# Modulated transformer block with windowed attention, pooling mix and squared-ReLU MLP

A Trainium2 kernel in Tile, and a series of changes to it. Each change is traced through the code, then its result is given.

The kernel splits the float32 matmul operands of its projections into a high and a low F32R part, and `three` sums three products of these parts in PSUM; the large projections are built from named block products such as `P1` to `P7`. Attention walks 32 units of head pair and column block through a software pipeline of N + 4 steps: in one step `scores` and `exps` serve one unit, and `share`, `turn`, `values` and `weighed` each serve a different earlier one. The second MLP projection calls `group` for each of NG = 8 pairs of hidden blocks, accumulating into four banks, one per token tile; `group` runs the two 64-row halves of the array side by side and separates its phases by Pool nops with manual dependencies. Tile supplies the semaphores and the slots of each tag, while `in_order` chains the instructions of the named engines in the order in which the code writes them.

## The inputs

The reference program's inputs, by name, type and shape:

~~~text
x: float32 [1, 1024, 1024]
c: float32 [1, 1024]
ctx: float32 [1, 256, 1024]
c_ctx: float32 [1024]
w_mod: float32 [1, 1024, 6144]
b_mod: float32 [1, 6144]
g_pre_mix: float32 [1, 1024]
g_post_mix: float32 [1, 1024]
g_pre_mlp: float32 [1, 1024]
g_post_mlp: float32 [1, 1024]
w_in: float32 [1, 1024, 2048]
pool_w: float32 [1, 4, 128, 128]
pool_scale: float32 [1, 512]
rpb: float32 [1, 8, 15, 31]
w_out: float32 [1, 1024, 1024]
w_mlp_in: float32 [1, 1024, 4096]
w_mlp_out: float32 [1, 4096, 1024]
~~~

## The kernel

This version passes the check below. Parts that the changes do not touch are left out, as marked.

~~~python
from contextlib import ExitStack, contextmanager
from itertools import chain, islice
import numpy as np
import concourse.bass as bass
import concourse.tile as tile
from concourse import mybir
from concourse.masks import make_identity
from concourse._compat import with_exitstack
F32 = mybir.dt.float32
F32R = mybir.dt.float32r
AF = mybir.ActivationFunctionType
ALU = mybir.AluOpType
PSUM = bass.MemoryType.PSUM
DRAM = bass.MemoryType.DRAM
P = 128
D = 1024
KT = D // P
SEQ = 1024
NT = SEQ // P
CTX = 256
GW = 64
NH = 8
HD = 64
KH, KW = 8, 16
ROWS = SEQ // GW
DFF = 4096
EPS = 1e-6
WINDOWS = (2, 4, 8, 16)
BIG = 3.0e38
QR, QC = 16, 8
NM = GW // QC
NLOC = 3 * P
NKEY = NLOC + CTX
TR, TC = 31, 31
ULEN = QR * TC - 7
# ... lines 36 to 64 left out
def hybrid_block(ctx, tc, x, ctx_in, w_mod, b_mod, gp1, gp2, w_in, pool_w, rpb, w_out, w1, w2, vectors,
# ... lines 66 to 68 left out
    const = ctx.enter_context(tc.tile_pool(name="const", bufs=1))
    wraw = ctx.enter_context(tc.tile_pool(name="wraw", bufs=4))
    whl = ctx.enter_context(tc.tile_pool(name="whl", bufs=8))
    act = ctx.enter_context(tc.tile_pool(name="act", bufs=33))
    small = ctx.enter_context(tc.tile_pool(name="small", bufs=1))
    dram = ctx.enter_context(tc.tile_pool(name="dram", bufs=1, space=DRAM))
    def cst(name, shape, dt=F32):
        return const.tile(shape, dt, tag=name, name=name)
    def sm(name, n, bufs=1):
        return small.tile([P, n], F32, tag=name.split("_")[0], name=name, bufs=bufs)
    def page(name, dt=F32):
        return act.tile([P, 1024], dt, tag="pg", name=name)
    @contextmanager
    def in_order(*engines):
# ... lines 83 to 87 left out
        for i in block.bb.instructions[n:]:
            if i.engine in engines:
                if i.engine in last:
                    tc.add_manual_dep(i, last[i.engine].name,
# ... lines 92 to 102 left out
    def mean_square(junk, src, ms):
        nc.scalar.activation(junk, src, AF.Square, scale=D ** -0.5, accum_out=ms)
    def rsqrt_of(name, ms, more=None):
        v = sm(f"v{name}", 1, 4)
        if more is None:
# ... lines 108 to 113 left out
    def high_part(src, hi, factor=1.0):
        if factor == 1.0:
            nc.scalar.copy(hi, src)
        else:
            nc.scalar.activation(hi, src, AF.Copy, scale=factor)
    def low_part(src, hi, lo, factor=1.0):
        if factor == 1.0:
            nc.vector.tensor_tensor(lo, src, hi.bitcast(F32), sub)
        else:
            nc.vector.scalar_tensor_tensor(lo, src, factor, hi.bitcast(F32), mul, sub)
    def split(src, hi, lo, factor=1.0):
        high_part(src, hi, factor)
        low_part(src, hi, lo, factor)
    behind, stepwise = [], []
    def caught_up():
        now, behind[:] = behind[:], []
        for f in now:
            f()
# ... lines 132 to 138 left out
    def load(name, src):
        raw = wraw.tile([P, 1024], F32, tag="raw", name=f"{name}w")
        nc.sync.dma_start(raw.rearrange("p (a b) -> p a b", b=src.shape[-1]), src)
        return raw
    def high_low(name, raw, factor=1.0):
        hi = whl.tile([P, 1024], F32R, tag="hl", name=f"{name}h")
        lo = whl.tile([P, 1024], F32R, tag="hl", name=f"{name}l")
        split(raw, hi, lo, factor)
        return hi, lo
    def add_to(to, more):
        nc.gpsimd.dma_start(to, more, accum_op=add)
    def pair(w, kk, c0, n):
        return w[2 * kk * P : (2 * kk + 2) * P, c0 : c0 + n].rearrange("(a p) f -> p a f", p=P)
    def wk(w, k, lo, c, n):
        return w[k // 2][lo][:, (k % 2) * 512 + c : (k % 2) * 512 + c + n]
    def three(ps, ahi, alo, bhi, blo, first, last, more=False):
        nc.tensor.matmul(ps, ahi, bhi, start=first, stop=False, skip_group_check=more)
        nc.tensor.matmul(ps, ahi, blo, start=False, stop=False, skip_group_check=more)
        nc.tensor.matmul(ps, alo, bhi, start=False, stop=last, skip_group_check=more)
    def modulated(tmp, name, src, scale, shift, hi, lo, n, on_act=False, kept=None):
        h = tmp.tile([P, 512], F32, tag="t", name=f"{name}t", bufs=7)[:, :n] if kept is None else kept
# ... lines 160 to 166 left out
    def mod_begin(name, c, alloc):
        acc = alloc(f"acc{name}")
        nc.gpsimd.memset(acc, 0.0)
        nc.gpsimd.dma_start(acc[0:1, :], b_mod[c * D : (c + 1) * D].rearrange("(o d) -> o d", o=1))
        return acc
    def mod_part(name, c, k):
        return load(f"wm{name}_{k}", w_mod[k * P : (k + 1) * P, c * D : (c + 1) * D])
    def mod_add(acc, w, sT, k):
        nc.vector.scalar_tensor_tensor(acc, w, sT[:, k : k + 1], acc, mul, add)
# ... lines 176 to 187 left out
    def mod_gain(gp, g, queue):
        quarters = gp.rearrange("(c o f) -> c o f", c=4, o=1)
        for c in range(4):
            queue.dma_start(g[32 * c : 32 * c + 32, :], quarters[c].to_broadcast([32, 256]))
        return g
    def mod_gate(name, acc, g, bank):
        nc.vector.tensor_tensor(acc[:, :256], mod_sums_of(name, acc, bank), g, mul)
    def mod_out(name, acc):
        gates[name] = dram.tile([1, D], F32, tag=f"g{name}", name=f"g{name}")
        for c in range(4):
            nc.gpsimd.dma_start(gates[name][:, c * 256 : (c + 1) * 256], acc[32 * c : 32 * c + 1, :256])
    gates = {}
    def gate_page(name):
        g = page(f"G{name}")
        nc.sync.dma_start(g, gates[name].to_broadcast([P, D]))
        return g
    ps_t = ctx.enter_context(tc.tile_pool(name="ps_t", bufs=2, space=PSUM))
    def lasting(name):
        return ps_t.tile([P, 512], F32, tag="T", name=name)
    sx = cst("sx", [P, KT])
    a2, s2 = cst("a2", [P, KT]), cst("s2", [P, KT])
    with tc.tile_pool(name="ps1", bufs=6, space=PSUM) as ps1, tc.tile_pool(name="tmp1", bufs=3) as tmp:
        def bank(name):
            if name[:2] == "pm" or name in ("pxt1_0", "pxt0_2", "pxt1_7", "pct2", "pct3"):
                return lasting(name)
            return ps1.tile([P, 512], F32, tag="mm", name=name)
        def once(name, shape):
            return tmp.tile(shape, F32, tag=name, name=name, bufs=1)
        ET = mybir.EngineType
# ... lines 217 to 222 left out
        def token_tile(name, src):
            t = page(name)
            nc.sync.dma_start(t, src)
            return t
        def mod_load(q, kh, w):
            src = w_mod[:, w * D + q * 256 : w * D + (q + 1) * 256].rearrange("(h k p) f -> h p k f", p=P, h=2)
            t = page(f"wm{q}_{kh}_{w}")
            nc.sync.dma_start(t.rearrange("p (k f) -> p k f", k=4), src[kh])
            return t
# ... lines 232 to 254 left out
        def normalised(name, t):
            nc.vector.tensor_scalar_mul(t, t, inverse[name])
        xT = [None] * KT
        def spare(ps, n):
            for _ in range(n):
                nc.tensor.transpose(ps, ident, ident)
        def turned(pts, ns, ks):
            for k in ks:
                for n in ns:
                    nc.tensor.transpose(pts[k][:, (n % 4) * P : (n % 4 + 1) * P], xn[n][:, k * P : (k + 1) * P], ident)
        def by_bands(copy, h, ks):
            for k in ks:
                if xT[k] is None:
# ... lines 268 to 312 left out
        def mod_kept(q, pm):
            mr = tmp.tile([P, 256], F32, tag="mrow", name=f"mrow{q}", bufs=2)
            nc.scalar.copy(mr, pm[:, :256])
            return mr
# ... lines 317 to 356 left out
        def latents(q):
            for b in range(2):
                for k in (2 * q, 2 * q + 1):
                    latent(b, k)
        wu0h, wu0l = (whl.tile([P, 1024], F32R, tag="hl", name=f"wu0{n}") for n in "hl")
# ... lines 362 to 399 left out
        def in_weights(name, raw, kk):
            return high_low(f"{name}{kk}", raw[kk], 1.0 if kk < 2 else -1.0)
# ... lines 402 to 407 left out
        def stored_sum(name, place, a, b):
            stored[name] = dram.tile([P, 4, 512], F32, tag=f"tok{name}", name=f"tok{name}")
# ... lines 410 to 413 left out
        column = {"K": 1024, "Q": 512}
        def weight_block(n, of):
            rows, c0 = (int(n[1]) - 1) * 512, column[of] + (int(n[2]) - 1) * 256
            return w_in[rows : rows + 512, c0 : c0 + 256].rearrange("(a p) f -> p a f", p=P)
        combined = {(n, of): dram.tile([P, 5, 256], F32, tag=f"w{of}{n}", name=f"w{of}{n}")[:, :4]
                    for n in ("T1", "T2", "T3", "T4") for of in "KQ"}
        def combined_copy(n, block):
            for of in "KQ":
                nc.sync.dma_start(combined[n, of], weight_block(block, of))
        def combined_more(n, block):
            for of in "KQ":
                add_to(combined[n, of], combined[block, of] if (block, of) in combined else weight_block(block, of))
# ... lines 426 to 486 left out
        kept_row = dram.tile([P, D], F32, tag="row", name="row")
# ... lines 488 to 495 left out
        def column_sums(name, acc, to, bank):
            nc.scalar.copy(acc[:, :256], mod_sums_of(name, acc, bank))
            mod_out(name, acc)
            nc.gpsimd.dma_start(to, gates[name].rearrange("o (k p) -> p (o k)", p=P))
# ... lines 500 to 502 left out
        def token_group(ps, w, hk):
            for k in range(KT):
                hi, lo = hk(k)
                three(ps, hi, lo, wk(w, k, 0, 0, 512), wk(w, k, 1, 0, 512), k == 0, k == KT - 1)
        ctx_tok = lambda i: lambda k: (hc[k][0][:, i * P : (i + 1) * P], hc[k][1][:, i * P : (i + 1) * P])
        lat_tok = lambda b, i: lambda k: (hx[b][k][:, i * P : (i + 1) * P], hx[b][k][:, 512 + i * P : 512 + (i + 1) * P])
        pwh, pwl = (tmp.tile([P, 512], F32R, tag=f"pw{n}", name=f"pw{n}", bufs=1) for n in "hl")
        dT = []
        def pooled(g, up):
# ... lines 512 to 521 left out
            ed = tmp.tile([P, 16], F32, tag="ed", name=f"ed{g}", bufs=2)
# ... lines 523 to 540 left out
        def difference(g):
            differences[g] = pooled(g, up[g]).rearrange("p (r m c) -> p m r c", r=QR, m=NM)
# ... lines 543 to 553 left out
        def context_kept(j):
            nc.scalar.copy(kc[:, j], pkc[j][:, :CTX])
            nc.vector.tensor_tensor(kc[:, j], kc[:, j], pkc[j][:, CTX:], add)
# ... lines 557 to 581 left out
        def pool_mixed(g):
            mp = mix["A11"][g] = wraw.tile([P, 1024], F32R, tag="raw", name=f"mix0_{g}")
            split(pools[g][:, :512], mp[:, :512], mp[:, 512:], -1.0)
# ... lines 585 to 609 left out
        def token_raw(name):
            raw = [tmp.tile([P, 512], F32, tag="t", name=f"{name}r{i}", bufs=7) for i in range(4)]
# ... lines 612 to 624 left out
        def pair_load(i):
            n, of = pairs[i]
            raws[i] = load(f"w{of}{n}", combined[n, of] if (n, of) in combined else weight_block(n, of))
        def pair_split(i):
            n, of = pairs[i]
            scale = 1.0 if of == "K" else -HD ** -0.5
            weights[n, of] = high_low(f"w{of}{n}", raws.pop(i), scale if n == "B11" else -scale)
        rows = [("sc", 4, k) for k in range(4, KT)] + [("a", 2, k) for k in range(KT)]
        def row_load(i):
            raws[rows[i]] = mod_part(*rows[i])
# ... lines 635 to 645 left out
        def fetch(n=1):
            for get, _, i in islice(loads, n):
                get(i)
        def use(step):
            for _, put, i in islice(uses, len(plan[step + 1]) if step + 1 < len(plan) else 0):
                put(i)
                fetch()
        def seventh(ps, j, a, w, begin):
            hi, lo = w
            for k in range(4):
# ... lines 656 to 688 left out
        def mask_page():
            mskp = page("msk")[:, : 2 * NLOC]
            nc.sync.dma_start(mskp, mask)
            msk.append(mskp.rearrange("p (a i r c) -> p a i r c", a=2, i=3, r=QR))
        def tables(j):
# ... lines 694 to 697 left out
            u = wraw.tile([P, 1024], F32, tag="raw", name="U0w") if j == 0 else page(f"U{j}")
# ... lines 699 to 713 left out
        query = lambda j, b: by_tile(qT[j][b])[:, :, ::-1]
        def result(of, j, b):
            if of == "K":
                if kT[j] is None:
# ... lines 718 to 724 left out
        operand = {"P1": ("A11", "B11"), "P2": ("A12", "B21"), "P6": ("S2", "T2"), "P5": ("S1", "T1"), "P3": ("S4", "B22"),
                   "P7": ("S3", "T3"), "P4": ("A22", "T4")}
        def kept_product(name, of, j, src):
            out = lambda i, b: result(of, i + j, b)
            if of == "Q":
                src = by_tile(src)
            if name == "P1":
                nc.scalar.copy(out(0, 1), src)
            elif name == "P2":
                nc.scalar.copy(out(0, 0), src)
            elif name == "P6":
                nc.vector.tensor_tensor(out(0, 1), src, out(0, 1), add)
# ... lines 737 to 742 left out
            else:
                nc.vector.tensor_tensor(out(0, 1), src, out(0, 1), sub)
        def half_product(name, of, j, banks):
            a, w = operand[name]
            seventh(banks[j], j, a, weights[w, of], name not in ("P2", "P3", "P4"))
        products = [(n, of) for n in ("P1", "P2", "P6", "P5", "P3") for of in "KQ"] + [("P7", "K"), ("P4", "K")]
        pool_order.__exit__(None, None, None)
        with in_order(ET.PE, ET.Pool, ET.Activation, ET.DVE, ET.SP) as pooling:
            banks = {of: [bank(f"p{of}{j}") for j in range(2)] for of in "KQ"}
            use(-1)
            for step, (n, of, j) in enumerate([(n, of, j) for n, of in products for j in range(2)]):
                half_product(n, of, j, banks[of])
                use(step)
                if step in (5, 9, 17):
# ... lines 757 to 768 left out
                if step in (21, 22):
                    for g in range(2):
                        pool_mixed(2 * (step - 21) + g)
                kept_product(n, of, j, banks[of][j])
    with (
        tc.tile_pool(name="ps_s", bufs=2, space=PSUM) as ps_s,
        tc.tile_pool(name="ps_o", bufs=1, space=PSUM) as ps_o,
        tc.tile_pool(name="att", bufs=1) as att,
    ):
        bank = lasting
        units = [(j, m) for j in range(4) for m in range(NM)]
        probs, least, sums, shares, turns, turned, fifths, heads = {}, {}, {}, {}, {}, {}, {}, {}
        pa, pz = (ps_o.tile([P, 512], F32, tag=n, name=n) for n in ("pa", "pz"))
        sides = (pa[:, 256:448], pz[:, :192])
        def scores(i):
            j, m = units[i]
            inner = 0 < m < NM - 1
            n = NKEY if inner else 4 * P
            o = 1 if m == 0 else 0
            q = qT[j][m // 4]
            cols = slice((m % 4) * P, (m % 4 + 1) * P)
            heads = [slice(e * HD, (e + 1) * HD) for e in range(2)]
            S = [ps_s.tile([P, 1024], F32, tag="S", name=f"S{j}_{m}_{e}") for e in range(2)]
            if inner:
                parts = ((128, kT[j][:, (m - 1) * P : (m + 2) * P]), (512, kc[:, j, :]))
            else:
                parts = ((0, kc[:, j, :]), (256, kT[j][:, (m + o - 1) * P : (m + o + 1) * P]))
            for c0, keys in parts:
                for e, hs in enumerate(heads):
                    nc.tensor.matmul(S[e][:, c0 : c0 + keys.shape[1]], q[hs, cols], keys[hs], start=True, stop=True)
            halves = lambda a: a.rearrange("p (a b) -> p a b", a=2)
            for e in range(2):
                t = tabs[j % 2][e]
                sp = att.tile([P, NKEY], F32, tag="sp", name=f"sp{j}_{m}_{e}", bufs=6)[:, :n]
                if inner:
                    s, bt, to = S[e][:, 128:768], t[:, :NKEY], sp
                else:
                    s, to = halves(S[e][:, 0:512]), halves(sp)
                    if o:
                        bt = halves(t[:, 2 * P : 8 * P])[:, :, P:]
                    else:
                        bt = halves(t[:, NLOC : NLOC + 512])
                nm = sm(f"nm_{i}_{e}", 1, 6)
                nc.vector.tensor_tensor_reduce(out=to, in0=s, in1=bt, scale=1.0, scalar=BIG, op0=add, op1=ALU.min,
                                               accum_out=nm)
                probs[i, e] = sp
                least[i, e] = nm
        def exps(i, e):
            if e == 0:
                sums[i] = sm(f"su_{i}", 2, 4)
            sp = probs[i, e]
            nc.scalar.activation(sp, sp, AF.Exp, bias=least[i, e], scale=-1.0, accum_out=sums[i][:, e : e + 1])
        def share(i):
            ri = sm(f"ri_{i}", 2, 2)
            nc.vector.reciprocal(ri, sums[i])
            shares[i] = att.tile([P, P], F32, tag="ri", name=f"rb{i}", bufs=2)
            nc.vector.tensor_copy(shares[i].rearrange("p (e t) -> p e t", e=2),
                                  ri.rearrange("p (e o) -> p e o", o=1).to_broadcast([P, 2, HD]))
        def turn(i):
            inner = 0 < units[i][1] < NM - 1
            t = [bank(f"T{i}_{h}") for h in range(2)]
            turned[i] = t
            halves = [slice(h * HD, (h + 1) * HD) for h in range(2)]
            def both(to, src):
                for h, hs in enumerate(halves):
                    nc.tensor.transpose(to(h), src(hs), ident[hs, hs])
            both(lambda h: sides[h][:, :HD], lambda hs: shares[i][hs])
            for e in range(2 if inner else 0):
                both(lambda h: sides[h][:, (e + 1) * HD : (e + 2) * HD], lambda hs: probs[i, e][hs, 4 * P : 5 * P])
            for c in range(4):
                for e in range(2):
                    o = (4 * e + c) * HD
                    both(lambda h: t[h][:, o : o + HD], lambda hs: probs[i, e][hs, c * P : (c + 1) * P])
        def fifth_kept(i):
            n = (3 if 0 < units[i][1] < NM - 1 else 1) * HD
            fifths[i] = att.tile([P, 384], F32, tag="px", name=f"px{i}", bufs=4).rearrange("p (h t) -> p h t", h=2)
            for h in range(2):
                nc.scalar.copy(fifths[i][:, h, :n], sides[h][:, :n])
        def turn_kept(i, h, copy):
            if h == 0:
                turns[i] = page(f"pt{i}").rearrange("p (e i t) -> p e i t", e=2, i=4)
            copy(turns[i].rearrange("p e i t -> p (e i) t")[:, :, h * HD : (h + 1) * HD],
                 turned[i][h].rearrange("p (a t) -> p a t", a=8))
        def values(i):
            j, m = units[i]
            vc = [vcp[:, 0:512], vcp[:, 512:1024]]
            if 0 < m < NM - 1:
                vs = vb[m - 1 : m + 2] + vc
            else:
                o = 1 if m == 0 else 0
                vs = vc + vb[m + o - 1 : m + o + 1]
            cols = slice((i % 2) * P, (i % 2 + 1) * P)
            for c, v in enumerate(vs):
                for e in range(2):
                    f = (2 * j + e) * HD
                    nc.tensor.matmul(pa[e * HD : (e + 1) * HD, cols], v[:, f : f + HD],
                                     turns[i][:, e, c] if c < 4 else fifths[i][:, :, (e + 1) * HD : (e + 2) * HD],
                                     start=(c == 0), stop=(c == len(vs) - 1))
        def weighed(i):
            j, m = units[i]
            if m == 0:
                heads[j] = page(f"f{j}")
            to = heads[j].rearrange("p (m h t) -> p m h t", h=2, t=HD)[:, m, ::-1, ::-1]
            nc.vector.tensor_tensor(to, pa[:, (i % 2) * P : (i % 2 + 1) * P].rearrange("p (h t) -> p h t", h=2),
                                    fifths[i][:, :, :HD], mul)
        N = len(units)
        kks = (0, 1, 2, 3)
        raw_o, wo = {}, {}
        LOADS, HALVES = (8, 16, 26, 28), (12, 14, 20, 22, 32, 33, 33, 34)
        lows = []
        def high(src, hi, lo):
            nc.scalar.copy(hi, src)
            lows.append(lambda: nc.vector.tensor_tensor(lo, src, hi.bitcast(F32), sub))
        def low():
            while lows:
                lows.pop(0)()
        def mixed_split(j):
            mp = mix["A12"][j] = page(f"mix0_{4 + j}", F32R)
            high(heads[j][:, :512], mp[:, :512], mp[:, 512:])
        def weight_split(n):
            kk, cs = kks[n // 2], slice(n % 2 * 512, n % 2 * 512 + 512)
            if n % 2 == 0:
                wo[kk] = [whl.tile([P, 1024], F32R, tag="hl", name=f"wo0_{kk}{x}") for x in "hl"]
            hi, lo = wo[kk]
            high(raw_o[0, kk][:, cs], hi[:, cs], lo[:, cs])
        def weight_load(h, kk):
            raw_o[h, kk] = page(f"wor{h}_{kk}")
            nc.sync.dma_start(raw_o[h, kk].rearrange("p (a f) -> p a f", a=2), pair(w_out, kk, h * 512, 512))
        ssm = [sm(f"ssm{h}", NT) for h in range(2)]
        mp1 = {}
        def out_sums(ps, a, w, t, begin):
            for k in range(4):
                mp = mix[a][k]
                three(ps, mp[:, t * P : (t + 1) * P], mp[:, 512 + t * P : 512 + (t + 1) * P],
                      wk(w, k, 0, 0, 512), wk(w, k, 1, 0, 512), begin and k == 0, k == 3, more=not begin)
        def out_kept(h, t, ps, jk):
            hs = slice(h * 512, (h + 1) * 512)
            if t not in mp1:
                mp1[t] = page(f"mp1_{t}")
            mean_square(jk, ps, ssm[h][:, t : t + 1])
            nc.vector.tensor_tensor(mp1[t][:, hs], ps, G1[:, hs], mul)
        def out_operand(name, k, src):
            mp = mix[name][k] = page(f"{name}_{k}", F32R)
            split(src, mp[:, :512], mp[:, 512:])
        def halves_of(name):
            both = [page(f"{name}{i}") for i in range(2)]
            return [both[t // 2][:, (t % 2) * 512 : (t % 2) * 512 + 512] for t in range(4)]
        both = [page(f"ss{i}") for i in range(2)]
        sa2 = [both[k // 2][:, (k % 2) * 512 : (k % 2) * 512 + 512] for k in range(4)]
        s3, s1a = [p[:, :512] for p in pools], [p[:, 512:] for p in pools]
        def out_load(name, row, col, pool=None):
            raw = page(name) if pool is None else pool.tile([P, 1024], F32, tag="raw", name=name)
            nc.sync.dma_start(halved(raw), out_block(row, col))
            return raw
        halved = lambda t: t.rearrange("p (a f) -> p a f", a=2)
        out_block = lambda kk, col: pair(w_out, kk, col * 512, 512)
        first_pool = in_order(ET.Pool)
        first_pool.__enter__()
        last_queries = [bank(f"pqv{j}") for j in range(2)]
        with in_order(ET.PE, ET.Activation, ET.DVE, ET.SP) as projected:
            def last_query(n, j):
                half_product(n, "Q", j, last_queries)
                kept_product(n, "Q", j, last_queries[j])
            for j in range(2):
                last_query("P7", j)
            for i in range(N + 4):
# ... lines 935 to 946 left out
                if i > 3:
                    weighed(i - 4)
                    if i % 8 == 3:
                        j = i // 8 - 1
                        add_to(s1a[j], heads[j][:, 512:])
                        add_to(sa2[j], heads[j][:, 512:])
                rest_of_bank = lambda name: pz[:, 256:]
                if i == 0:
                    gain = mod_gain(gp1, att.tile([P, 256], F32, tag="gp", name="gpa"), nc.sync)
                if i == 4:
                    mod_gate("a", accs["a"], gain, rest_of_bank)
                    mod_out("a", accs["a"])
                    accs["sh"] = page("accsh2")
                    nc.sync.dma_start(accs["sh"], kept_row)
                if i == 5:
                    column_sums("sc", accs["sc"], scale2, rest_of_bank)
# ... lines 963 to 968 left out
                if i in (5, 6):
                    for k in (2 * i - 10, 2 * i - 9):
                        nc.sync.dma_start(sa2[k], s3[k])
                if 8 < i < N and i % 8 == 7:
                    j = i // 8 - 1
                    add_to(heads[j][:, :512], sa2[j])
                low()
                if i > 0 and i % 8 == 0:
                    mixed_split(i // 8 - 1)
                for n, at in enumerate(HALVES):
                    if at == i:
                        weight_split(n)
                if i < N:
                    scores(i)
                else:
# ... lines 984 to 986 left out
                    if t % 2 == 0:
                        xs = ps_s.tile([P, 1024], F32, tag="S", name=f"pox{t}")
                        x += [xs[:, :512], xs[:, 512:]]
                    out_sums(x[t], "A11", wo, t, True)
                    nc.scalar.copy(s1[t], x[t])
                if 1 < i <= N + 1:
                    turn(i - 2)
                    fifth_kept(i - 2)
                if i < N:
                    exps(i, 0)
                if 1 < i <= N + 1:
                    turn_kept(i - 2, 0, nc.scalar.copy)
                if i < N:
                    exps(i, 1)
                if 1 < i <= N + 1:
                    turn_kept(i - 2, 1, nc.vector.tensor_copy)
                if i < 2:
                    last_query("P4", i)
                if 0 < i <= N:
                    share(i - 1)
                if 2 < i <= N + 2:
                    values(i - 3)
                if i > N:
                    out_operand("S1", i - N - 1, s1a[i - N - 1])
            low()
            for t in range(4):
                out_sums(x[t], "A12", [wo[2], wo[3]], t, False)
            t2 = [out_load(f"to2_{kk}w", kk, 1, wraw) for kk in (2, 3)]
# ... lines 1015 to 1024 left out
            junk = lambda t: att.tile([P, NKEY], F32, tag="sp", name=f"jo0_{t}", bufs=6)[:, :512]
# ... lines 1026 to 1034 left out
    with tc.tile_pool(name="ps2", bufs=6, space=PSUM) as ps2:
      def bank(name):
          if name[:3] == "phv" or name in ("poz_0", "poz_1") or name[:2] in ("px", "py") and name[-2:] in ("_3", "_7"):
              return lasting(name)
          return ps2.tile([P, 512], F32, tag="mm", name=name)
      with ExitStack() as tmp2:
        tmp = tmp2.enter_context(tc.tile_pool(name="tmp2", bufs=4))
        out_weights = lambda name, raw: [high_low(f"{name}_{i}", r) for i, r in enumerate(raw)]
        def out_junk(h, t):
            return tmp.tile([P, 512], F32, tag="t", name=f"jo{h}_{t}")
        def out_less(h, t, a, b):
            c = tmp.tile([P, 512], F32, tag="z", name=f"co{h}_{t}", bufs=7)
            nc.vector.tensor_tensor(c, a, b, sub)
            return c
        def out_square(h, t, c):
            mean_square(out_junk(h, t), c, ssm[h][:, t : t + 1])
        def out_gated(h, t, c):
            if t not in mp1:
                mp1[t] = page(f"mp1_{t}")
            hs = slice(h * 512, (h + 1) * 512)
            nc.vector.tensor_tensor(mp1[t][:, hs], c, G1[:, hs], mul)
        def out_bank_sums(name, a, w):
            ps = [bank(f"{name}_{t}") for t in range(4)]
            for t in range(4):
                out_sums(ps[t], a, w, t, True)
            return ps
        x1d = [dram.tile([P, D], F32, tag=f"x1_{t}", name=f"x1_{t}") for t in range(NT)]
        rows, root = {}, {}
        def row_load(t):
            rows[t] = page(f"xr{t}")
            nc.sync.dma_start(rows[t], xg[t])
        def row_root(t):
            root[t] = rsqrt_of(f"m_{t}", ssm[0][:, t : t + 1], ssm[1][:, t : t + 1])
# ... lines 1068 to 1073 left out
        def row_squared(t):
            root[t] = sm(f"sx_{t}", 1, 4)
            mean_square(mp1[t], rows[t], root[t])
        def row_second(t):
            root[t] = rsqrt_of(f"n_{t}", root[t])
        def row_scaled(t):
            nc.vector.tensor_scalar_mul(mp1[t], rows[t], root[t])
# ... lines 1081 to 1140 left out
        def transposed(b, kp):
# ... lines 1142 to 1148 left out
            return pts
        def normal_pair(b, kp, pts, both=True):
            f = page(f"nf{b}_{kp}")
            a, d = (less_a2, less_s2) if b == (kp < 2) else (a2, s2)
# ... lines 1153 to 1160 left out
        def token_part(name, kp, f):
            hi, lo = page(f"th{name}_{kp}", F32R), page(f"tl{name}_{kp}", F32R)
            step_split(f, hi, lo)
            tok[name, kp] = hi, lo
        def pair_made(kp, pts):
            plain[0, kp] = normal_pair(0, kp, pts)
            token_part("B11" if kp < 2 else "B21", kp % 2, plain[0, kp])
        def first_less(t):
            c[t, 0] = out_less(0, t, v[t - 4], u2[t - 4])
        def gate_steps(h, t):
            src = c[t] if h else c[t, 0]
            out_square(h, t, src)
            out_gated(h, t, src)
# ... lines 1174 to 1232 left out
        def second_half():
            nf = dict((kp, normal_pair(1, kp, transposed(1, kp), kp % 2 == 0)) for kp in (0, 2, 1, 3))
            return [nf[0], nf[1]], [nf[2], nf[3]]
# ... lines 1236 to 1251 left out
        NF = DFF // P
        NPAIR = NF // 2
        EARLY, SPILLED = 10, 6
        hidd = {n: [dram.tile([P, 1024], F32, tag=f"hd{n}_{g}", name=f"hd{n}_{g}") for g in range(NPAIR // 2)]
                for n in ("A11", "A12", "A22", "S1", "S2", "S3", "S4")}
        s1d = [dram.tile([P, 512], F32, tag=f"s1_{p}", name=f"s1_{p}") for p in range(SPILLED)]
        NG = NPAIR // 2
        blocks = lambda v: v.rearrange("p (a f) -> p a f", a=4)
        def weight_parts(p, which):
# ... lines 1261 to 1268 left out
            def combined(n, x, y, op):
                made[n] = blocks(tmp.tile([P, 512], F32, tag="t", name=f"{n}_{p}"))
                nc.vector.tensor_tensor(made[n], x, y, op)
            for n in which:
# ... lines 1273 to 1281 left out
                w = whl.tile([P, 1024], F32R, tag="hl", name=f"wp{n}_{p}")
                step_split(src, blocks(w[:, :512]), blocks(w[:, 512:]), -1.0 if n in ("A12", "A22") else 1.0)
                yield w
        def product(ps, w, name, begin):
            for k in range(4):
                hi, lo = (t[:, (k % 2) * 512 : (k % 2) * 512 + 512] for t in tok[name, k // 2])
                three(ps, w[:, k * P : (k + 1) * P], w[:, 512 + k * P : 512 + (k + 1) * P], hi, lo,
                      begin and k == 0, k == 3, more=not begin)
        def part(name):
            return tmp.tile([P, 512], F32, tag="z", name=name, bufs=7)
        def squared(src, r):
            nc.scalar.activation(r, src, AF.Relu)
            nc.scalar.activation(r, r, AF.Square)
        def kept(name, p):
            return hidd[name][p // 2][:, (p % 2) * 512 : (p % 2) * 512 + 512]
        later, fixed = [], []
        def flush():
            now, later[:] = later[:], []
            for f in now:
                f()
# ... lines 1302 to 1306 left out
        def keep(name, p, src):
            nc.scalar.dma_start(kept(name, p), src)
# ... lines 1309 to 1314 left out
        def sequence():
            for p in range(NPAIR):
                yield from weight_parts(p, ("S2", "S1", "S3", "S4", "A22") if p < EARLY else
                                        ("A11", "S2", "S1", "S3", "A12", "S4", "A22"))
        coming_parts, ready = chain(early_sequence(), sequence()), []
        def more():
            ready.extend(islice(coming_parts, 1))
        def step(ps, name, begin):
            more()
            product(ps, ready.pop(0), name, begin)
            flush()
# ... lines 1326 to 1335 left out
        def first_sum(p):
            x = bank(f"phx{p}")
            step(x, "B11", True)
            return x, first_kept(p, x)
# ... lines 1340 to 1343 left out
                def square():
                    nc.vector.tensor_tensor(r11, r11, r11, mul)
                    behind.append(lambda: keep("A11", p, r11))
# ... lines 1347 to 1351 left out
        def second_sum(p, x):
            step(x, "B21", False)
            return second_kept(p, x)
# ... lines 1355 to 1361 left out
        def combine_last(p, r12, sa, sb):
            nc.vector.tensor_tensor(sb[:, 512:], r12, sa[:, 512:], sub)
            defer(keep, "S4", p, sb[:, 512:])
        spilled = []
        def reload(p):
            spilled.append(part(f"u2_{p}"))
            nc.sync.dma_start(spilled[-1], s1d[p])
# ... lines 1369 to 1426 left out
        def columns(raw, i, h, g):
            nc.sync.dma_start(raw.rearrange("p (a f) -> p a f", a=2), w2v[i][:, 2 * g : 2 * g + 2, h * 512 : (h + 1) * 512])
            return raw
        def wcols(name, i, h, g):
            return columns(wraw.tile([P, 1024], F32, tag="raw", name=f"{name}_{g}"), i, h, g)
        def split_pages(name, raw):
            hi, lo = page(f"{name}h", F32R), page(f"{name}l", F32R)
            split(raw, hi, lo)
            return hi, lo
        def hidden(name, g, early=False):
            if early:
                r = wraw.tile([P, 1024], F32, tag="raw", name=f"hr{name}_{g}")
            else:
                r = tmp.tile([P, 1024], F32, tag="h", name=f"hr{name}_{g}", bufs=4)
            nc.sync.dma_start(r, hidd[name][g])
            return split_pages(f"hh{name}_{g}", r)
        def operands(name, g, made=None):
            made = made or high_low
            if name == "P1":
# ... lines 1446 to 1466 left out
        AHEAD = 3
# ... lines 1468 to 1474 left out
        def prepare():
            i = coming.pop(0) if coming else None
            if i:
                made[i] = operands(*i, split_pages if i in (("P4", NG - 2), ("P4", NG - 1)) else None)
        early = {}
        two_sums = page("s1")
        with tc.issue_after(added[ET.DVE]), tc.issue_after(added[ET.Activation]), in_order(ET.Activation, ET.DVE) as first_part:
            last_product()
            stepwise.append(True)
            between, xs, ending = row_steps(), {}, None
            for p in range(0, EARLY, 2):
                for sum in (1, 2):
                    for q in (p, p + 1):
# ... lines 1488 to 1496 left out
                        if sum == 1:
                            ending = lambda q=q: early.update({q: first_kept(q, xs[q])})
                        else:
                            ending = lambda q=q: second_kept(q, xs[q])
            ending()
            caught_up()
# ... lines 1503 to 1506 left out
        with tc.issue_after(first_part[ET.Activation]), tc.issue_after(first_part[ET.DVE]):
            reload(0)
            block_pair(0, lambda: None)
        row_b, acc_b = mod_sum("b", 5, page, sx), []
        for p in range(1, NPAIR - 1):
            block_pair(p, lambda: acc_b.extend(islice(row_b, 1 if p >= EARLY else 0)))
        assert next(row_b, None) is None
        first_order.__exit__(None, None, None)
        fixed.append(True)
        with tc.issue_after(first[ET.PE]), in_order(ET.PE, ET.Activation, ET.DVE, ET.SP):
            block_pair(NPAIR - 1, prepare, final=True)
            tmp2.close()
            tmp = tmp2.enter_context(tc.tile_pool(name="tmp3", bufs=4))
            def four(name):
                return [bank(f"{name}_{t}") for t in range(4)]
            def halves(name):
                both = [page(f"{name}{i}") for i in range(2)]
                return [both[t // 2][:, (t % 2) * 512 : (t % 2) * 512 + 512] for t in range(4)]
            def token_sums(ps, t, groups, first, last, more):
                n = 2 * len(groups)
                for j in range(n):
                    a, w = groups[j // 2]
                    o = (j % 2) * 512
                    three(ps[t], a[0][:, o + t * P : o + (t + 1) * P], a[1][:, o + t * P : o + (t + 1) * P],
                          w[0][:, o : o + 512], w[1][:, o : o + 512], first and j == 0, last and j == n - 1, more=more)
            crossings = {}
            def after(i, before):
                tc.add_manual_dep(i.ins, before.ins.name,
                                  mybir.DependencyInfo(mybir.DependencyClass.Sync, mybir.DependencyReason.DATA),
                                  reason="rows of the array")
            def group(ps, name, g, more=False, last=False):
                prepare()
                a, w = made.pop((name, g))
                begin, end = g == 0 and not more, last or g == NG - 1
                for n, tokens in enumerate(((0, 1), (2, 3), (1, 0), (3, 2))):
                    crossing = crossings.pop((id(ps), n % 2), None)
                    for j in range(2):
                        o = j * 512
                        for i, (al, wl) in enumerate(((0, 0), (0, 1), (1, 0))):
                            for rows, t in zip((slice(0, HD), slice(HD, P)), tokens):
                                mm = nc.tensor.matmul(ps[t], a[al][rows, o + t * P : o + (t + 1) * P], w[wl][rows, o : o + 512],
                                                      start=begin and n < 2 and j + i == 0,
                                                      stop=end and n > 1 and j == 1 and i == 2, skip_group_check=True)
                                if crossing:
                                    after(mm, crossing)
                                    crossing = None
                    crossings[id(ps), n % 2] = nc.gpsimd.nop()
                    after(crossings[id(ps), n % 2], mm)
            sq = [sm(f"sy{h}", NT) for h in range(2)]
            rows = {}
            def half(m, h):
                return rows[m][:, h * 512 : (h + 1) * 512]
            def gated(m, h, src, root=False):
                jk = tmp.tile([P, 512], F32, tag="t", name=f"jy{h}_{m}", bufs=3)
                mean_square(jk, src, sq[h][:, m : m + 1])
                rs = rsqrt_of(f"y_{m}", sq[0][:, m : m + 1], sq[1][:, m : m + 1]) if root else None
                nc.vector.tensor_tensor(half(m, h), src, G2[:, h * 512 : (h + 1) * 512], mul)
                return rs
            ending = []
            def end():
                for m, rs, xt, cuts in ending:
                    for c in range(cuts):
                        cs = slice(c * D // cuts, (c + 1) * D // cuts)
                        nc.vector.scalar_tensor_tensor(xt[:, cs], rows[m][:, cs], rs, xt[:, cs], mul, add)
                        nc.sync.dma_start(og[m][:, :, cs], xt[:, cs])
                ending.clear()
            def finish(m, h, src, xt, cuts, more=None):
                if more is not None:
                    c = tmp.tile([P, 512], F32, tag="t", name=f"c{m}", bufs=3)
                    nc.vector.tensor_tensor(c, src, more, add)
                    src = c
                end()
                ending.append((m, gated(m, h, src, True), xt, cuts))
            pg = bank("pgb")
            x = four("pyx")
            for g in range(NG):
                if g == 1:
                    gain = mod_gain(gp2, page("gpb")[:, :256], nc.gpsimd)
                if g == 3:
                    mod_gate("b", acc_b[-1], gain, lambda name: pg)
                    mod_out("b", acc_b[-1])
                group(x, "P1", g)
            s1 = halves("s1")
            for t in range(4):
                nc.scalar.copy(s1[t], x[t])
            y = four("pyy")
            for g in range(NG):
                group(y, "P6", g)
                if g == NG // 2:
                    G2 = gate_page("b")
                if g == NG - 1:
                    u2 = halves("u2")
                    for t in range(4):
                        nc.vector.tensor_tensor(u2[t], y[t], s1[t], add)
                group(x, "P2", g, more=True)
            for t in range(4):
                rows[t] = page(f"row{t}")
                gated(t, 0, x[t])
            v, z = four("pyv"), four("pyz")
            for g in range(NG):
                group(v, "P7", g)
                if g == NG - 1:
                    for t in range(4):
                        rows[4 + t] = page(f"row{4 + t}")
                        nc.vector.tensor_tensor(half(4 + t, 1), v[t], u2[t], add)
                group(z, "P5", g)
# ... lines 1613 to 1628 left out
            for m in range(4):
                xts[m] = wraw.tile([P, 1024], F32, tag="raw", name=f"xo{m}")
# ... lines 1631 to 1641 left out
_OUT = ((1, SEQ, D), "float32")
def kernel(x, c, ctx, c_ctx, w_mod, b_mod, g_pre_mix, g_post_mix, g_pre_mlp, g_post_mlp,
# ... lines 1644 to 1658 left out
    args = [nc.dram_tensor(f"in_{n}", a.shape, mybir.dt.from_np(a.dtype), kind="ExternalInput").ap()
            for n, a in ins.items()]
    args.append(nc.dram_tensor("out_0", (SEQ, D), F32, kind="ExternalOutput").ap())
# ... lines 1662 to 1666 left out
~~~

## The check

Each version is built for the chip and then run in the instruction-level simulator with its race detector on. The run must end, and the outputs must be finite and agree with the reference within bounds. A version can fail by a data race (a PSUM bank conflict among them), a semaphore race, a deadlock, NaN or inf, wrong values, a read of memory that it has not written, or a refusal by the build. The simulator fills memory that was never written with NaN and refuses most reads of bytes that still belong to an earlier tile. Tile gives a tile its slot at its first write; tiles of one tag take their slots in the order in which the code first writes them, while other ready work may be reordered; a deadlock over slots is found when the kernel is built.

## Change 1, to the kernel above

~~~diff
--- before.py
+++ after.py
@@ -862,7 +862,7 @@
                 for e in range(2):
                     f = (2 * j + e) * HD
                     nc.tensor.matmul(pa[e * HD : (e + 1) * HD, cols], v[:, f : f + HD],
-                                     turns[i][:, e, c] if c < 4 else fifths[i][:, :, (e + 1) * HD : (e + 2) * HD],
+                                     turns[i][:, e, c] if c < 4 else fifths[i][:, :, e * HD : (e + 1) * HD],
                                      start=(c == 0), stop=(c == len(vs) - 1))
         def weighed(i):
             j, m = units[i]
@@ -1529,29 +1529,11 @@
                     o = (j % 2) * 512
                     three(ps[t], a[0][:, o + t * P : o + (t + 1) * P], a[1][:, o + t * P : o + (t + 1) * P],
                           w[0][:, o : o + 512], w[1][:, o : o + 512], first and j == 0, last and j == n - 1, more=more)
-            crossings = {}
-            def after(i, before):
-                tc.add_manual_dep(i.ins, before.ins.name,
-                                  mybir.DependencyInfo(mybir.DependencyClass.Sync, mybir.DependencyReason.DATA),
-                                  reason="rows of the array")
             def group(ps, name, g, more=False, last=False):
                 prepare()
-                a, w = made.pop((name, g))
-                begin, end = g == 0 and not more, last or g == NG - 1
-                for n, tokens in enumerate(((0, 1), (2, 3), (1, 0), (3, 2))):
-                    crossing = crossings.pop((id(ps), n % 2), None)
-                    for j in range(2):
-                        o = j * 512
-                        for i, (al, wl) in enumerate(((0, 0), (0, 1), (1, 0))):
-                            for rows, t in zip((slice(0, HD), slice(HD, P)), tokens):
-                                mm = nc.tensor.matmul(ps[t], a[al][rows, o + t * P : o + (t + 1) * P], w[wl][rows, o : o + 512],
-                                                      start=begin and n < 2 and j + i == 0,
-                                                      stop=end and n > 1 and j == 1 and i == 2, skip_group_check=True)
-                                if crossing:
-                                    after(mm, crossing)
-                                    crossing = None
-                    crossings[id(ps), n % 2] = nc.gpsimd.nop()
-                    after(crossings[id(ps), n % 2], mm)
+                for t in range(4):
+                    token_sums(ps, t, [made.pop((name, g)) if t == 3 else made[name, g]], g == 0 and not more,
+                               last or g == NG - 1, more)
             sq = [sm(f"sy{h}", NT) for h in range(2)]
             rows = {}
             def half(m, h):
~~~

The change rewrites `group` to call `token_sums` over all 128 rows for each token tile, without the Pool nops, and makes `values` take its fifth operand from `fifths[i]` at column block `e` rather than `e + 1`. Two things are to be checked: whether each bank `ps[t]` gets its start and stop flags once per accumulation, and whether the block `values` reads holds the probabilities that `fifth_kept` stored.

`token_sums` receives one pair, so `n` is 2 and `j` runs over 0 and 1. It passes `first and j == 0` and `last and j == n - 1` to `three`, which puts `start` on its first matmul and `stop` on its third. With `g == 0 and not more`, each bank `ps[t]` starts once, at group 0. It stops at `NG - 1` = 7. `P2` comes with `more=True`, so it never starts and adds to the sums of `P1`. The first place holds.

`turn` still writes the transposed `shares[i]` to `sides[h][:, :HD]` and the fifth key block of head `e` to columns `(e + 1) * HD` onwards. For an inner unit `fifth_kept` copies all 192 columns unchanged. So block 0 holds reciprocals, block 1 the probabilities of head 0 and block 2 those of head 1.

`values` now reads block `e` at `c` = 4. Head 0 multiplies the last 128 context values by reciprocals, and head 1 multiplies them by head 0's probabilities. Every block was written, so the data is finite. `m` from 1 to 6 is inner, so 24 of the 32 units put wrong sums into `pa`, and the output carries wrong values.

Verdict: it gives wrong values.

Result: the version gave wrong values.

~~~text
output 0 (1, 1024, 1024): relative error 5.233e-02 (under 2e-2 is asked for); farthest at (0, 648, 816): -0.08442294597625732 for -2.2891640663146973
~~~

## Change 2, to the kernel above

~~~diff
--- before.py
+++ after.py
@@ -1529,29 +1529,11 @@
                     o = (j % 2) * 512
                     three(ps[t], a[0][:, o + t * P : o + (t + 1) * P], a[1][:, o + t * P : o + (t + 1) * P],
                           w[0][:, o : o + 512], w[1][:, o : o + 512], first and j == 0, last and j == n - 1, more=more)
-            crossings = {}
-            def after(i, before):
-                tc.add_manual_dep(i.ins, before.ins.name,
-                                  mybir.DependencyInfo(mybir.DependencyClass.Sync, mybir.DependencyReason.DATA),
-                                  reason="rows of the array")
             def group(ps, name, g, more=False, last=False):
                 prepare()
-                a, w = made.pop((name, g))
-                begin, end = g == 0 and not more, last or g == NG - 1
-                for n, tokens in enumerate(((0, 1), (2, 3), (1, 0), (3, 2))):
-                    crossing = crossings.pop((id(ps), n % 2), None)
-                    for j in range(2):
-                        o = j * 512
-                        for i, (al, wl) in enumerate(((0, 0), (0, 1), (1, 0))):
-                            for rows, t in zip((slice(0, HD), slice(HD, P)), tokens):
-                                mm = nc.tensor.matmul(ps[t], a[al][rows, o + t * P : o + (t + 1) * P], w[wl][rows, o : o + 512],
-                                                      start=begin and n < 2 and j + i == 0,
-                                                      stop=end and n > 1 and j == 1 and i == 2, skip_group_check=True)
-                                if crossing:
-                                    after(mm, crossing)
-                                    crossing = None
-                    crossings[id(ps), n % 2] = nc.gpsimd.nop()
-                    after(crossings[id(ps), n % 2], mm)
+                for t in range(4):
+                    token_sums(ps, t, [made.pop((name, g)) if t == 3 else made[name, g]], g == 0 and not more,
+                               last or g == NG - 1, more)
             sq = [sm(f"sy{h}", NT) for h in range(2)]
             rows = {}
             def half(m, h):
~~~

The change replaces the half-row matmuls of `group`, with their Pool nops and manual dependencies, by one `token_sums` call over all 128 rows for each of four token tiles. Two things are to be checked: whether `made[name, g]` stays available until its last token tile has used it, and whether the start and stop flags let each bank `ps[t]` accumulate every product of its groups, `P2` after `P1` included.

For `t` = 0, 1 and 2 the list holds `made[name, g]`; only `t == 3` evaluates `made.pop((name, g))`. The entry is therefore present for all four calls, and `prepare()` runs before the first of them. The operand tiles keep their slots until their last accessor, which is the matmul of the fourth tile. The first place holds.

Each `ps[t]` is a [P, 512] F32 tile, one whole bank. `start` is set on a single matmul, `g` = 0 with `j` = 0; the other 47 of the 8 groups' 48 matmuls per bank add to it. `P2` has `more=True`, so it has no `start`. The Trainium skill's page "PSUM — Partial Sum Buffer" says such a matmul adds where the bits are set and that a ScalarE access leaves them alone, so `P2` adds to `P1` after `nc.scalar.copy(s1[t], x[t])`. The starts of `P6` clear only the banks of `y`.

Every matmul of `group` now spans all 128 rows, so no bank has two row tiles. The page "TensorE: Matmul & The Clock Gate" says matmuls start and complete in program order, which orders the sums without the nops. The three products are the same.

Verdict: it passes the check.

Result: the version passed the check.

## Change 3, on top of change 2

~~~diff
--- before.py
+++ after.py
@@ -870,7 +870,7 @@
                 heads[j] = page(f"f{j}")
             to = heads[j].rearrange("p (m h t) -> p m h t", h=2, t=HD)[:, m, ::-1, ::-1]
             nc.vector.tensor_tensor(to, pa[:, (i % 2) * P : (i % 2 + 1) * P].rearrange("p (h t) -> p h t", h=2),
-                                    fifths[i][:, :, :HD], mul)
+                                    shares[i].rearrange("p (h t) -> p h t", h=2), mul)
         N = len(units)
         kks = (0, 1, 2, 3)
         raw_o, wo = {}, {}
~~~

The change makes `weighed` multiply the sums in `pa` by `shares[i]` directly, in place of the copy of its transpose held in the first columns of `fifths[i]`. Two things are to be checked: whether `shares[i]` has its heads and tokens on the same partitions and columns as `pa`, and whether the two slots of tag `ri` suffice for `shares[i]` to live until `weighed(i)`.

`sums[i]` is accumulated per partition, and a partition of `probs[i, e]` is a query. So `shares[i]` holds at partition p, column c, the reciprocal for query p and head c // 64. `values` writes `pa[e * HD : (e + 1) * HD, cols]` with `v` as the stationary operand, so a partition of `pa` is a feature of head p // 64 and a column is a query. The two layouts are transposed, and the product would be wrong. That is a fault in values, but the build has to succeed before it can appear.

`share(i)` runs in step i + 1 and `weighed(i)` in step i + 4. Until now the last reader was the transpose of `turn(i)` in step i + 2. With `weighed` reading `shares[i]`, units 0 and 1 hold both slots of tag `ri` in `att` when step 3 reaches `share(2)`.

Its `nc.vector.tensor_copy` needs a third slot. Unit 0's slot is released by `weighed(0)`, a vector instruction of step 4. `in_order(ET.PE, ET.Activation, ET.DVE, ET.SP)` chains that instruction behind the copy of step 3. The copy waits for `weighed(0)` and `weighed(0)` waits for the copy: a deadlock over slots.

Verdict: it deadlocks.

Result: the version deadlocked.

~~~text
DeadlockException: Deadlock detected!
Tile rb2_2288 (needed by I-2289, InstTensorCopy from kernel.py::825) is waiting for a slot of tag 'ri' of pool 'att' (bufs=2); all of that tag's slots are held by rb0_2173, rb1_2239.
If the tiles on a line above must be live at the same time, raise bufs= for their tag or give some of them another tag.
  line 1644, in kernel: with tile.TileContext(nc) as tc:
~~~

## Change 4, on top of change 2

~~~diff
--- before.py
+++ after.py
@@ -779,7 +779,8 @@
         units = [(j, m) for j in range(4) for m in range(NM)]
         probs, least, sums, shares, turns, turned, fifths, heads = {}, {}, {}, {}, {}, {}, {}, {}
         pa, pz = (ps_o.tile([P, 512], F32, tag=n, name=n) for n in ("pa", "pz"))
-        sides = (pa[:, 256:448], pz[:, :192])
+        sides = (pa[:, 256:384], pz[:, :128])
+        inverse = {}
         def scores(i):
             j, m = units[i]
             inner = 0 < m < NM - 1
@@ -821,9 +822,12 @@
         def share(i):
             ri = sm(f"ri_{i}", 2, 2)
             nc.vector.reciprocal(ri, sums[i])
-            shares[i] = att.tile([P, P], F32, tag="ri", name=f"rb{i}", bufs=2)
-            nc.vector.tensor_copy(shares[i].rearrange("p (e t) -> p e t", e=2),
-                                  ri.rearrange("p (e o) -> p e o", o=1).to_broadcast([P, 2, HD]))
+            inverse[i] = dram.tile([2, P], F32, tag=f"inv{i % 6}", name=f"inv{i}")
+            nc.sync.dma_start(inverse[i].rearrange("e t -> t e"), ri)
+        def spread(i):
+            shares[i] = att.tile([P, P], F32, tag="ri", name=f"rb{i}", bufs=4)
+            for e in range(2):
+                nc.sync.dma_start(shares[i][e * HD : (e + 1) * HD], inverse[i][e : e + 1, :].to_broadcast([HD, P]))
         def turn(i):
             inner = 0 < units[i][1] < NM - 1
             t = [bank(f"T{i}_{h}") for h in range(2)]
@@ -832,18 +836,18 @@
             def both(to, src):
                 for h, hs in enumerate(halves):
                     nc.tensor.transpose(to(h), src(hs), ident[hs, hs])
-            both(lambda h: sides[h][:, :HD], lambda hs: shares[i][hs])
             for e in range(2 if inner else 0):
-                both(lambda h: sides[h][:, (e + 1) * HD : (e + 2) * HD], lambda hs: probs[i, e][hs, 4 * P : 5 * P])
+                both(lambda h: sides[h][:, e * HD : (e + 1) * HD], lambda hs: probs[i, e][hs, 4 * P : 5 * P])
             for c in range(4):
                 for e in range(2):
                     o = (4 * e + c) * HD
                     both(lambda h: t[h][:, o : o + HD], lambda hs: probs[i, e][hs, c * P : (c + 1) * P])
         def fifth_kept(i):
-            n = (3 if 0 < units[i][1] < NM - 1 else 1) * HD
-            fifths[i] = att.tile([P, 384], F32, tag="px", name=f"px{i}", bufs=4).rearrange("p (h t) -> p h t", h=2)
+            if not 0 < units[i][1] < NM - 1:
+                return
+            fifths[i] = att.tile([P, 256], F32, tag="px", name=f"px{i}", bufs=4).rearrange("p (h t) -> p h t", h=2)
             for h in range(2):
-                nc.scalar.copy(fifths[i][:, h, :n], sides[h][:, :n])
+                nc.scalar.copy(fifths[i][:, h], sides[h])
         def turn_kept(i, h, copy):
             if h == 0:
                 turns[i] = page(f"pt{i}").rearrange("p (e i t) -> p e i t", e=2, i=4)
@@ -862,7 +866,7 @@
                 for e in range(2):
                     f = (2 * j + e) * HD
                     nc.tensor.matmul(pa[e * HD : (e + 1) * HD, cols], v[:, f : f + HD],
-                                     turns[i][:, e, c] if c < 4 else fifths[i][:, :, (e + 1) * HD : (e + 2) * HD],
+                                     turns[i][:, e, c] if c < 4 else fifths[i][:, :, e * HD : (e + 1) * HD],
                                      start=(c == 0), stop=(c == len(vs) - 1))
         def weighed(i):
             j, m = units[i]
@@ -870,7 +874,7 @@
                 heads[j] = page(f"f{j}")
             to = heads[j].rearrange("p (m h t) -> p m h t", h=2, t=HD)[:, m, ::-1, ::-1]
             nc.vector.tensor_tensor(to, pa[:, (i % 2) * P : (i % 2 + 1) * P].rearrange("p (h t) -> p h t", h=2),
-                                    fifths[i][:, :, :HD], mul)
+                                    shares[i].rearrange("p (h t) -> p h t", h=2), mul)
         N = len(units)
         kks = (0, 1, 2, 3)
         raw_o, wo = {}, {}
@@ -1002,6 +1006,8 @@
                     turn_kept(i - 2, 1, nc.vector.tensor_copy)
                 if i < 2:
                     last_query("P4", i)
+                if 1 < i <= N + 1:
+                    spread(i - 2)
                 if 0 < i <= N:
                     share(i - 1)
                 if 2 < i <= N + 2:
~~~

The change sends the reciprocals through DRAM tiles `inverse[i]`, broadcasts them into `shares[i]` in a new `spread` step, and drops the transposed shares from `sides` and `fifths`. Two things are to be checked: whether the slots of the two tags `ri`, in `att` and in `small`, are free when `spread` and `share` refill them, and whether `shares[i]` as loaded matches the head rows and token columns of `pa` in `weighed`.

`spread(i)` fills a slot of `ri` in step i + 2, and `weighed(i)`, its only reader, runs in step i + 4. The fourth tile back, `shares[i - 4]`, is read in step i, so four slots leave room. `share(i)` writes `inverse[i]` in step i + 1. The tag `ri` of `small` has two slots; the DMA that reads `share(i - 2)`'s stands in step i - 1. Each wait for a slot of `ri` points to an earlier step, so the chained engine orders close no circle, and Tile orders the DRAM write of `share(i)` before the reads in `spread(i)`.

`ri` has queries on partitions and heads in two columns. The view `"e t -> t e"` stores it as one row of 128 queries per head. Each row is broadcast to `shares[i][e * HD : (e + 1) * HD]`, so partition p, column t holds the reciprocal of head p // 64 and query t, which is the layout of `pa`.

In `sides`, head `e` now occupies block `e`, and `values` reads block `e`. `fifth_kept` returns early unless the unit is inner, where `turn` has written all 128 columns; only inner units have `c` = 4.

Verdict: it passes the check.

Result: the version passed the check.
